# A change to a kernel

A Trainium2 kernel in raw Bass. Each change is traced through the code before it is run; then its result is given, and at the end why.

## The inputs

From the reference program:

~~~python
D_MODEL = 1024
BATCH = 1
SEQ = 256
DEPTH = 2
GRID_W = 64
CTX_LEN = 256
CHUNK = 64
SHORT_CONV = 3
GLA_HEADS = 4
GLA_DK = 128
GLA_DV = 256
GLA_GATE_RANK = 16
GLA_GATE_TAU = 16.0
SSD_HEADS = 16
SSD_HEADDIM = 64
SSD_STATE = 128
SSD_GROUPS = 2
DT_MIN = 0.001
DT_MAX = 0.1
CONF_CH = D_MODEL
CONF_KERNEL = 31
GDN_HEADS = 8
GDN_DK = 128
GDN_DV = 128
N_EXPERTS = 16
EC_CAPACITY = 2
EXPERT_FF = D_MODEL
GLA_QK = GLA_HEADS * GLA_DK
GLA_V = GLA_HEADS * GLA_DV
SSD_INNER = SSD_HEADS * SSD_HEADDIM
SSD_BC = SSD_GROUPS * SSD_STATE
GDN_QK = GDN_HEADS * GDN_DK
GDN_V = GDN_HEADS * GDN_DV
AB_SPLITS = (GLA_QK, GLA_QK, GLA_V, GLA_V, 2 * GLA_GATE_RANK, SSD_INNER, SSD_INNER, SSD_BC, SSD_BC, 2 * SSD_HEADS)
IN_AB = 2 * GLA_QK + 2 * GLA_V + 2 * GLA_GATE_RANK + 2 * SSD_INNER + 2 * SSD_BC + 2 * SSD_HEADS
AB_MIX = GLA_V + SSD_INNER
CD_SPLITS = (CONF_CH, CONF_CH, GDN_QK, GDN_QK, GDN_V, GDN_V, 2 * GDN_HEADS, 2 * GDN_HEADS)
CD_MIX = CONF_CH + GDN_V
~~~

The reference program's inputs, by name, type and shape:

~~~text
x: float32 [1, 256, 1024]
c: float32 [1, 1024]
ctx: float32 [1, 256, 1024]
c_ctx: float32 [1024]
mod_w: float32 [2, 1024, 6144]
mod_b: float32 [2, 6144]
norm1_g: float32 [2, 1024]
norm2_g: float32 [2, 1024]
ab_w_in: float32 [1, 1024, 5696]
ab_b_in: float32 [1, 5696]
ab_w_out: float32 [1, 2048, 1024]
ab_b_out: float32 [1, 1024]
gla_w_gate2: float32 [1, 2, 16, 512]
gla_b_gate2: float32 [1, 2, 512]
gla_norm_g: float32 [1, 1024]
ssd_conv_w: float32 [1, 3, 1536]
ssd_conv_b: float32 [1, 1536]
ssd_dt_bias: float32 [1, 2, 16]
ssd_a_log: float32 [1, 2, 16]
ssd_d: float32 [1, 16]
ssd_norm_g: float32 [1, 1024]
cd_w_in: float32 [1, 1024, 6176]
cd_b_in: float32 [1, 6176]
cd_w_out: float32 [1, 2048, 1024]
cd_b_out: float32 [1, 1024]
conf_dw_w: float32 [1, 31, 1024]
conf_dw_b: float32 [1, 1024]
conf_ln_g: float32 [1, 1024]
conf_ln_b: float32 [1, 1024]
gdn_conv_w: float32 [1, 3, 3072]
gdn_a_log: float32 [1, 2, 8]
gdn_dt_bias: float32 [1, 2, 8]
gdn_norm_g: float32 [1, 1024]
moe_router: float32 [2, 1024, 16]
moe_w1: float32 [2, 16, 1024, 1024]
moe_w3: float32 [2, 16, 1024, 1024]
moe_w2: float32 [2, 16, 1024, 1024]
final_norm_g: float32 [1024]
~~~

## The kernel

This version passes the check below. Parts that the changes do not touch are left out, as marked.

~~~python
from contextlib import ExitStack
import concourse.bass as bass
from concourse import mybir
ALU = mybir.AluOpType
ACT = mybir.ActivationFunctionType
F32 = mybir.dt.float32
I32 = mybir.dt.int32
BF16 = mybir.dt.bfloat16
AX = mybir.AxisListType
P = 128
D = 1024
KD = D // P
SEQ = 256
T = 2 * SEQ
NT = T // P
# ... lines 16 to 23 left out
Q = E // 4
# ... lines 25 to 41 left out
CONF_STEPS = [(0, 7), (7, 13), (13, 19), (19, 25), (25, 31)]
RING = 3
# ... lines 44 to 49 stand in the diff
def expert_loads(layer, gi):
    if gi < RING:
        return [(0, 4)]
    if gi == 12 * Q - 1:
        return [(3, 1)]
    quarters = [q for q in range(4) if (gi, q) not in SPARE[layer]]
    if gi < 3 * RING:
        return [(q, 1) for q in quarters]
    if gi == 12 * Q - 2:
        cut = [q for q in quarters if q % 2 == 0 or ring_place(layer, gi, q) % (4 * RING) == 0]
    else:
        cut = [q for q in quarters if q == 0 or ring_place(layer, gi, q) % (4 * RING) == 0]
    return [(q, end - q) for q, end in zip(cut, cut[1:] + [4])]
def late_loads(layer, gi):
    return sum(q >= 2 for q, n in expert_loads(layer, gi)) if gi == 12 * Q - 2 else 0
# ... lines 65 to 71 stand in the diff
        return [(f"mod{layer}{r}", i, 1) for i in range(2)]
    g = mod(0, 0)
# ... lines 74 to 94 left out
        for n, (stage, i, dmas) in enumerate(self.groups):
# ... lines 96 to 100 left out
def hybrid_backbone(nc, A, out):
    rg = Ring()
    assert tuple(rg.place[rg.first[f"moe{layer}"]] % RING for layer in range(2)) == MOE_SLOT
    with ExitStack() as ctx:
        def sem(name):
            return ctx.enter_context(nc.semaphore(name))
        def sb(name, shape, dt=F32, stack=ctx):
            return stack.enter_context(nc.sbuf_tensor(name, shape, dt))
        bank01 = ctx.enter_context(nc.psum_tensor("bank01", [P, 2, 512], F32))
        bank23 = ctx.enter_context(nc.psum_tensor("bank23", [P, 2, 512], F32))
        ps = [bank01[:, 0, :], bank01[:, 1, :], bank23[:, 0, :], bank23[:, 1, :]] \
# ... lines 112 to 114 left out
        hT = sb("hT", [P, KD, T])
        cols = sb("cols", [P, NCOLS])
        modT = sb("modT", [P, 2, 12, 4, 2])
# ... lines 118 to 125 stand in the diff
        rstd = sb("rstd", [P, T])
        iota1 = sb("iota1", [P, CAP])
# ... lines 128 to 136 left out
        with ExitStack() as st:
            mixA = sb("mixA", [P, 8, T], F32, st)
# ... lines 139 to 160 left out
            with ExitStack() as s2:
# ... lines 162 to 169 left out
                row1 = sb("row1", [P, T], F32, s2)
                sqb = sb("sqb", [P, T], F32, s2)
# ... lines 172 to 179 stand in the diff
                states = [[s_in[:, 0, :], s_in[:, 1, :]], [s_in[:, 2, :], small[:, :]]]
                squared = [sqb[:, :], hT[:, 4, :], hT[:, 5, :], mrow[:, :]]
        with ExitStack() as st:
            xgs = sb("xgs", [P, 2, 2, KD, P], F32, st)
            htok = sb("htok", [P, NT, D], F32, st)
            early = sb("early", [P, 4096], F32, st)
            pick = sb("pick", [P, 2, 2, E * CAP], F32, st)
            pgate = sb("pgate", [P, 2, 2, E * CAP], F32, st)
            gateT = sb("gateT", [P, 2, Q, SEQ], F32, st)
            pickw = sb("pickw", [48, 2, SEQ], F32, st)
            router = rst64[:, 0:KD * 32].rearrange("p (k e) -> p k e", e=32)
            aff = sb("aff", [P, NT, E], F32, st)
            affc = sb("affc", [P, 2, 48], F32, st)
# ... lines 193 to 202 left out
        with ExitStack() as st:
            gluR = sb("gluR", [P, KD, ROWS, PADW], F32, st)
            og = sb("og", [P, KD, SEQ], F32, st)
            k_t = sb("k_t", [P, KD, NT, P], F32, st)
            q_t = sb("q_t", [P, KD, 2, P], F32, st)
            v_t = sb("v_t", [P, KD, NT, P], F32, st)
            wk = sb("wk", [P, 5, T], F32, st)
            gts = sb("gts", [P, 7, NT, 2, 8], F32, st)
            alogx = sb("alogx", [P, 1], F32, st)
            rkq = sb("rkq", [P, KD, 6], F32, st)
            onr = sb("onr", [P, KD, 2], F32, st)
            fmask = sb("fmask", [P, 6, 64], I32, st)
            hmask = sb("hmask", [P, 6, 64], I32, st)
            pmask = sb("pmask", [P, 5, 64], F32, st)
            emask = sb("emask", [P, 2, P], F32, st)
            trim = sb("trim", [P, 2, 64], F32, st)
            id64 = sb("id64", [P, 64], F32, st)
            conf = x[:, :, 0:SEQ]
            wkf = wk[:, :, :].rearrange("p a b -> p (a b)")
            cpad2 = wkf[:, 0:4 * (SEQ + 2)].rearrange("p (a b c) -> p a b c", a=2, b=2)
# ... lines 223 to 254 left out
        stream = [sem(f"stream{i}") for i in range(4)]
# ... lines 256 to 258 left out
        def sg(name):
            if name not in S:
                S[name] = sem(name)
            return S[name]
        block = ctx.enter_context(nc.Block())
        def prime(eng, name):
            for _ in range(2):
                eng.drain().then_inc(sg(name), 1)
        def slot(n):
            return ring[:, rg.place[n] % RING, :, :]
        def ring_quarters(layer, gi, q, n=1):
            at = ring_place(layer, gi, q) % (4 * RING)
            return ring[:, :, :, :].rearrange("p a b n -> p (a b) n")[:, at:at + n, :].rearrange("p b n -> p (b n)")
        def load_experts(sp, first, layer):
# ... lines 273 to 285 left out
            if layer == 0:
                sp.wait_ge(sg("ssd_y"), 8)
# ... lines 288 to 291 left out
                sp.dma_start(hT[:, :, :].rearrange("p k t -> p (k t)"), part(RING, 0, 4096)).then_inc(spare_in, 16)
            else:
# ... lines 294 to 301 left out
                sp.dma_start(hT[:, :, 0:SEQ], part(RING, 0, 2048).rearrange("p (k t) -> p k t", t=SEQ)).then_inc(spare_in, 16)
# ... lines 303 to 310 left out
                sp.dma_start(hT[:, :, SEQ:T], part(RING, 2048, 2048).rearrange("p (k t) -> p k t", t=SEQ)).then_inc(spare_in, 16)
                sp.wait_ge(sg("logits_turned"), 2)
                sp.dma_start(pgate[:, 0, :, :].rearrange("p a c -> p (a c)"), part(RING + 1, 4096, 1024)).then_inc(spare_in, 16)
            for gi in range(RING, 12 * Q):
# ... lines 315 to 317 left out
                for q, n in expert_loads(layer, gi):
                    free(gi, q + n - 1)
                    sp.dma_start(ring_quarters(layer, gi, q, n), part(gi, 2048 * q, 2048 * n)).then_inc(spare_in if gi == last - 1 and q >= 2 else stream[gi % 4], 16)
        def load_group(sp, n, stage, i):
# ... lines 322 to 325 left out
            elif stage in ("gla", "ssd", "cd"):
                w = A["cd_w"] if stage == "cd" else A["ab_w"]
                base, count = {"gla": (0, 25), "ssd": (25, 20), "cd": (0, 49)}[stage]
                m = 1 if stage == "gla" and i == 0 else min(8, count - i)
                sp.dma_start(ring[:, s, :, :].rearrange("p a (b n) -> p (a b) n", b=2)[:, 0:m, :],
                             w[base + i:base + i + m].rearrange("c p n -> p c n")).then_inc(got, 16)
# ... lines 332 to 356 left out
        PLAN = {"gla": plan("gla", AB_GLA, GLA_KINDS, "ab_b", 0), "ssd": plan("ssd", AB_SSD, SSD_KINDS, "ab_b", len(AB_GLA)),
                "cd": plan("cd", CD_ALL, CD_KINDS, "cd_b", 0)}
        PAIRS = [PLAN["gla"][j:j + 2] for j in range(1, 17, 2)] + [PLAN["ssd"][j:j + 2] for j in range(0, 20, 2)]
# ... lines 360 to 411 left out
        def turn_source(p):
            if p["kind"] == "bm":
# ... lines 414 to 418 left out
        conv_turn = [p["turn"] for made in PLAN.values() for p in made if p["conv"] is not None]
        SSD_ITEMS = [(g, d, i) for g in range(2) for i in range(3) for d in range(2)]
# ... lines 421 to 426 stand in the diff
            return ps[2 + 2 * (c % 2) + c // 4][:, 256 * (c // 2 % 2):256 * (c // 2 % 2) + 256]
# ... lines 428 to 435 left out
        def norm_tokens(cw, g):
            n = cw // 4
            return slice(T - cw + n * g, T - cw + n * g + n)
        def h_wait(eng, i, k):
            if i and k >= NORM_ACT:
                eng.wait_ge(sg("h_shifted"), (KD - NORM_ACT) * (i - 1) + k - NORM_ACT + 1)
            else:
                eng.wait_ge(sg("h_ready"), (KD + NORM_ACT * (i - 1) if i else 0) + k + 1)
# ... lines 444 to 448 left out
        def _(sp):
            sp.dma_start(cols[:, :], A["cols"]).then_inc(consts_in, 16)
            sp.dma_start(x[:, :, :], A["xT"].rearrange("(k p) t -> p k t", p=P)).then_inc(consts_in, 16)
            for n, (stage, i, dmas) in enumerate(rg.groups):
                if stage in ("moe0", "moe1"):
                    if i == 0:
                        load_experts(sp, n, int(stage[3]))
                    continue
# ... lines 457 to 462 stand in the diff
                             hT[:, 4 * half:4 * half + 4, SEQ:T]).then_inc(sg("out_written"), 16)
            sp.wait_ge(sg("out_written"), 32)
        @block.tensor
        def _(pe):
# ... lines 467 to 469 left out
            def keep_warm(n, bank):
                for _ in range(n):
                    mm(ps[bank][:, 0:P], ident[:, :], ident[:, :], start=True, stop=True, skip_group_check=True)
            def modulation_rows(layer, r, halves=(0, 1)):
# ... lines 474 to 477 left out
                for kh in halves:
# ... lines 479 to 483 left out
                    for k in range(4):
                        for g in range(4):
                            last = mm(ps[6][32 * g:32 * g + 32, :], act_c[:, 4 * kh + k, :], w[:, g, k, :],
                                      start=(kh == 0 and k == 0), stop=(kh == 1 and k == 3),
                                      tile_position=(0, 32 * g))
# ... lines 489 to 493 left out
            def modulation_turn(layer, r):
# ... lines 495 to 497 left out
                if layer or r:
                    pe.wait_ge(sg("mod_added"), 3 * layer + r)
                for q in range(4):
                    nc.tensor.transpose(ps[7][:, q * P:(q + 1) * P], mrow[:, q * P:(q + 1) * P], ident[:, :])
                pe.drain().then_inc(sg("mod_turned"), 1)
# ... lines 503 to 505 left out
            def cd_between(j):
                if j == 24:
                    gdn_gates()
                if j in CD_HALVES:
                    r, kh = CD_HALVES[j]
                    if (r, kh) == (2, 0):
                        pe.wait_ge(sg("gate_gap"), 2)
# ... lines 513 to 657 left out
            def gla():
# ... lines 659 to 666 left out
                def direction(h, d, more):
# ... lines 668 to 670 left out
                    for c in range(NC):
                        b = 64 * (c % 2)
                        last = mm(gla_kv_at(c), kdt[b:b + 64, c // 2, :],
                                  g_v[b:b + 64, bass.ds(2 * h, 2), c // 2, :], start=True, stop=True, skip_group_check=True,
                                  tile_position=(b, 0))
# ... lines 676 to 685 left out
                    for c in range(NC):
# ... lines 687 to 689 left out
                        last = mm(ps[6 + c // 4][b:b + 64, 256 * (c // 2 % 2):256 * (c // 2 % 2) + 256],
                                  QG[n % 3][:, 64 * c:64 * c + 64], sS[:, c, :], start=False, stop=True, skip_group_check=True,
                                  tile_position=(0, b))
# ... lines 693 to 711 left out
            def ssd_gates():
                pe.wait_ge(sg("turn_copied"), counts_ssd)
                pe.wait_ge(sg("conv_silu"), 12)
                for g in range(2):
                    for t in range(NT):
                        tt = slice(t * P, (t + 1) * P)
                        last = mm(ps[4 + g][:, tt], bmc[:, g, tt], cmc[:, g, tt], start=True, stop=True, skip_group_check=True)
                    last.then_inc(sg("ssd_cb"), 1)
                pe.wait_ge(sg("gate_cums"), 1)
                pe.wait_ge(sg("pair_out"), summed(4 * len(PAIRS)))
                for t in range(NT):
                    nc.tensor.transpose(ps[0][:, t * P:(t + 1) * P], dtc[:, t * P:(t + 1) * P], ident[:, :])
                    nc.tensor.transpose(ps[1][:, t * P:(t + 1) * P], ac[:, t * P:(t + 1) * P], ident[:, :])
# ... lines 725 to 748 stand in the diff
                    if v:
                        pe.wait_ge(sg("ssd_ws"), v)
                    mm(ps[6], bm_t[:, g, ssd_order(d, i), :], wv[v % 2], start=True, stop=True).then_inc(sg("kv"), 1)
                def item_inter(v):
                    g, d, i = SSD_ITEMS[v]
                    pe.wait_ge(sg("ssd_state"), v + 1)
                    mm(ps[6], cmc[:, g, tiles[ssd_order(d, i + 1)]], states[d][i % 2], start=True, stop=True).then_inc(sg("ssd_inter"), 1)
                def item_add(v):
                    g, d, i = SSD_ITEMS[v]
# ... lines 758 to 760 left out
                    for c in range(4):
                        last = mm(ps[c][:, tiles[ssd_order(d, i + 1)]], ws[v % 2][:, c * P:(c + 1) * P], ident[:, :],
                                  start=(v % 6 == 0), stop=True, skip_group_check=True)
                    last.then_inc(sg("ssd_acc"), 1)
                def outputs(k, q):
# ... lines 766 to 771 left out
                    for n in range(3 * q, 3 * q + 3):
                        kind, t = n // 4, n % 4
                        if kind and t == 0:
# ... lines 775 to 781 stand in the diff
                        last.then_inc(sg("ssd_y"), 1)
# ... lines 783 to 793 stand in the diff
                        item_add(SSD_ACC[z])
                    outputs(k, q)
                    if z - 1 in SSD_KV:
                        item_inter(SSD_KV[z - 1])
# ... lines 798 to 801 left out
            def gdn_gates():
                pe.wait_ge(sg("gate_cums"), 2)
                pe.wait_ge(sg("mod_added"), 5)
                for t in range(NT):
                    nc.tensor.transpose(ps[7][:, t * P:(t + 1) * P], gcb[:, t * P:(t + 1) * P], ident[:, :])
                mm(ps[6][:, 0:256], ones[:, :], albuf2, start=True, stop=True).then_inc(sg("gate_cums_turned"), 1)
            def gdn():
                tiles = [slice(t * P, (t + 1) * P) for t in range(NT)]
# ... lines 810 to 968 left out
                def fill(it, n):
# ... lines 970 to 1055 left out
            def out_projection_ab():
                def product(v, n):
                    bank, half, k0, right, start = {1: (0, 0, 0, [mixA[:, k, 0:SEQ] for k in range(8)], True),
# ... lines 1059 to 1109 left out
            def route(layer, streams):
                tiles = [t for t in range(NT) if t // 2 in streams]
# ... lines 1112 to 1133 left out
                nc.tensor.transpose(ps[3][:, 0:P], lgT, ident[:, :]).then_inc(sg("logits_turned"), 1)
# ... lines 1135 to 1149 left out
            def experts(layer, streams):
# ... lines 1151 to 1184 left out
                def product(q, gi, kh, lhs, banks, ks=range(4)):
# ... lines 1186 to 1191 left out
                    for k in ks:
# ... lines 1193 to 1196 left out
                        if expert_loads(layer, g) and k == expert_loads(layer, g)[0][0]:
                            if g < RING:
                                pe.wait_ge(landed[n % RING], rg.landed[n])
                            else:
                                pe.wait_ge(stream[g % 4], stream_landed(layer, g))
                        for s in streams:
                            for j in range(4):
                                last = mm(ps[banks + s][32 * j:32 * j + 32, :], lhs[s][:, 4 * kh + k, 32 * j:32 * j + 32],
                                          piece(g, k, j), start=(kh == 0 and k == 0), stop=(kh == 1 and k == 3),
                                          tile_position=(0, 32 * j))
# ... lines 1207 to 1333 left out
        def _(act):
# ... lines 1335 to 1337 left out
            def modulation(layer, r):
                act.wait_ge(sg("mod_rows"), 3 * layer + r + 1)
                if 3 * layer + r:
                    act.wait_ge(sg("mod_turned"), 3 * layer + r)
                act.drain()
                A_(mrow[:, :], ps[6][:, :], ACT.Copy).then_inc(sg("mod_row_copied"), 1)
            def norm(i, layer, which, cw):
                if i == 0:
                    act.wait_ge(consts_in, 48)
                    for k in range(KD // 2):
                        A_(hT[:, k, T - cw:T], x[:, k, T - cw:T], ACT.Square).then_inc(sg("norm_squared"), 1)
# ... lines 1349 to 1366 left out
            def gla_exps(n):
# ... lines 1368 to 1374 left out
                A_(K1[d], K1[d], ACT.Exp, scale=1.0 / 16).then_inc(sg("gla_exps"), 1)
            def gla_logits(n):
                h, d = n // 2, n % 2
                act.wait_ge(sg("gla_gz"), n + 1)
                A_(gz, ps[6 + n % 2][:, :], ACT.Identity, bias=col("gla_bg", 4 * d + h)).then_inc(sg("gla_z"), 1)
            def gla_softplus(n):
# ... lines 1381 to 1385 left out
                A_(gl, gu, ACT.Ln, bias=1.0).then_inc(sg("gla_lnz"), 1)
# ... lines 1387 to 1392 left out
            def finish_conv(p, dest, conv_bias):
# ... lines 1394 to 1396 left out
                A_(to, conv_sum(p)[:, p["c0"]:T], ACT.Silu, bias=conv_bias(p)).then_inc(sg("conv_silu"), 1)
# ... lines 1398 to 1409 left out
            def project_gla(dest):
                p = PLAN["gla"][0]
                act.wait_ge(sg("proj_done"), 1)
                A_(dest(p), ps[0][:, :], ACT.Identity, bias=p["bias"]).then_inc(sg("proj_evacuated"), 1)
# ... lines 1414 to 1430 left out
            def project_ssd(dest, conv_bias):
                def finish(u):
                    for p in PAIRS[u] if u >= GLA_PAIRS else []:
                        if p["how"] == "conv":
                            finish_conv(p, dest, conv_bias)
                for u in range(GLA_PAIRS, len(PAIRS)):
                    copy_part(u, 0)
# ... lines 1438 to 1447 stand in the diff
                for j, p in enumerate(made):
                    bank, c0 = ps[p["no"] % 4], p["c0"]
                    act.wait_ge(sg("proj_done"), p["no"] + 1 - 4 * len(PAIRS))
                    if p["how"] == "conv":
# ... lines 1452 to 1457 left out
                        A_(conv_pad(p)[:, s0:2, 1:SEQ + 1], bank[:, c0:T].rearrange("p (s t) -> p s t", t=SEQ), ACT.Identity,
                           bias=p["bias"]).then_inc(sg("proj_evacuated"), 1)
                        act.drain().then_inc(sg("conv_in"), 1)
                    elif p["how"] in ("gate", "glu"):
# ... lines 1462 to 1464 left out
                        A_(gsig[i % 2] if p["how"] == "gate" else gval[i % 2], bank[:, SEQ:T],
                           ACT.Sigmoid if p["how"] == "gate" else ACT.Identity, bias=p["bias"]).then_inc(sg("proj_evacuated"), 1)
                        if p["how"] == "glu":
                            act.drain().then_inc(sg("glu_in"), 1)
                    else:
                        A_(dest(p), bank[:, c0:T], ACT.Silu if p["how"] == "silu" else ACT.Identity,
                           bias=p["bias"]).then_inc(sg("proj_evacuated"), 1)
# ... lines 1472 to 1480 left out
            def gate_softplus(j):
                if j + 1 in CD_HALVES and CD_HALVES[j + 1][1] == 1:
                    modulation(1, CD_HALVES[j + 1][0])
                if j in CD_HALVES and CD_HALVES[j][1] == 1:
                    act.wait_ge(sg("mod_turned"), 3 + CD_HALVES[j][0] + 1)
                if j == 30:
                    act.wait_ge(sg("gate_gap"), 2)
                    A_(egl2, egl2, ACT.Exp)
                    A_(negc, gcT, ACT.Exp)
                    A_(ekd, ekd, ACT.Exp).then_inc(sg("gate_exps"), 1)
# ... lines 1491 to 1500 left out
                if j == 6:
                    act.wait_ge(sg("sp_abs"), 2)
                    A_(alogx[0:64, :], cols[0:64, COL_AT["gdn_alog"]:COL_AT["gdn_alog"] + 1], ACT.Exp)
                    A_(g_u[0:64, :], g_u[0:64, :], ACT.Exp, scale=-1.0).then_inc(sg("sp_u"), 1)
# ... lines 1505 to 1507 left out
            def gdn():
# ... lines 1509 to 1529 left out
                def decay(n, d):
# ... lines 1531 to 1538 left out
                    A_(e, e, ACT.Exp, scale=-1.0).then_inc(sg("gdn_E"), 1)
# ... lines 1540 to 1603 left out
                for k in range(KD):
                    act.wait_ge(sg("conf_scaled"), k + 1)
                    A_(conf[:, k, :], conf[:, k, :], ACT.Silu, bias=col("conf_bb", k), scale=col("conf_g", k)).then_inc(sg("conf_done"), 1)
# ... lines 1607 to 1624 left out
            def route(layer, streams):
                n = 2 * len(streams)
                for m in range(2 * n):
# ... lines 1628 to 1630 left out
                    if m == 1:
                        act.wait_ge(sg("logits_shifted"), layer + 1)
                        A_(aff[:, NT - n:NT, :], aff[:, NT - n:NT, :], ACT.Exp).then_inc(sg("aff_exp"), 1)
            def experts(layer, streams):
# ... lines 1635 to 1676 left out
                for dt in range(KD):
                    act.wait_ge(sg("moe_added"), 8 * (Q * layer + Q - 1) + dt + 1)
                    A_(hT[:, dt, cc], x[:, dt, cc], ACT.Square).then_inc(sg("norm_squared"), 1)
            def ssd_softplus(j):
                if j == 6:
                    act.wait_ge(sg("sp_abs"), 1)
                    A_(alog_e[64:128, :], cols[64:128, COL_AT["ssd_alog"]:COL_AT["ssd_alog"] + 1], ACT.Exp)
                    A_(sp_u[64:128, :], sp_u[64:128, :], ACT.Exp, scale=-1.0).then_inc(sg("sp_u"), 1)
# ... lines 1685 to 1687 left out
            def ssd_gates():
                act.wait_ge(sg("gate_gap"), 1)
                A_(albuf[:, :, :], albuf[:, :, :], ACT.Ln)
# ... lines 1691 to 1709 stand in the diff
                        act.wait_ge(sg("ssd_sums"), c - 3)
                    A_(squared[c % 4], zmix[:, c, :], ACT.Square).then_inc(sg("ssd_squares"), 1)
# ... lines 1712 to 1763 left out
            act.dma_start(dsk[:, :], A["ssd_d"].broadcast_to([P, SH])).then_inc(consts_in, 16)
# ... lines 1765 to 1769 left out
            act.dma_start(vbias[:, :, :].rearrange("p e c -> p (e c)"), A["gla_bv"].broadcast_to([P, 8 * P])).then_inc(consts_in, 16)
# ... lines 1771 to 1798 left out
        def _(dve):
            V = nc.vector
            def modulation(layer, r):
                dve.wait_ge(sg("mod_turned"), 3 * layer + r + 1)
                src = ps[7][:, :].rearrange("p (q g s) -> p g q s", q=4, g=4)[:, :, :, 0:2]
                bias = col(f"mod_b{layer}", 16 * r, 16).rearrange("p (g q) -> p g q", g=4).unsqueeze(3).broadcast_to([P, 4, 4, 2])
                V.tensor_tensor(modT[:, layer, 4 * r:4 * r + 4, :, :], src, bias, ALU.add)
                dve.drain().then_inc(sg("mod_added"), 1)
# ... lines 1807 to 1811 left out
            def squares(cw):
                for k in range(KD // 2, KD):
                    xk = x[:, k, T - cw:T]
                    V.tensor_tensor(hT[:, k, T - cw:T], xk, xk, ALU.mult).then_inc(sg("norm_squares2"), 1)
# ... lines 1816 to 1822 left out
            def norm(i, cw):
# ... lines 1824 to 1827 left out
                for k in range(KD):
                    V.tensor_tensor(hT[:, k, c0:T], x[:, k, c0:T], norm_bank(i)[:, 0:cw], ALU.mult).then_inc(sg("norm_scaled"), 1)
# ... lines 1830 to 1882 left out
            def pair_sum(u, n, dest):
# ... lines 1884 to 1889 left out
                V.scalar_tensor_tensor(to, pair_banks(u)[bank], p["bias"], src, ALU.add, ALU.add).then_inc(sg("pair_out"), 1)
# ... lines 1891 to 1977 left out
            def gate_softplus(j):
# ... lines 1979 to 1981 left out
                if j == 25:
# ... lines 1983 to 1989 left out
                    V.tensor_tensor(ekd, egl2, gcT, ALU.subtract).then_inc(sg("gate_gap"), 1)
# ... lines 1991 to 2012 left out
                if j == 20:
# ... lines 2014 to 2020 left out
                    last.then_inc(sg("gate_cums"), 1)
# ... lines 2022 to 2033 left out
            def gdn():
                tiles = [slice(t * P, (t + 1) * P) for t in range(NT)]
# ... lines 2036 to 2038 left out
                def keys(n):
# ... lines 2040 to 2045 left out
                    V.tensor_tensor(k_t[:, n, :, :], k_t[:, n, :, :],
                                    skT[:, :, 0, n:n + 1].broadcast_to([P, NT, P]), ALU.mult).then_inc(sg("gdn_Kt"), 1)
# ... lines 2048 to 2052 left out
                def level(p, l):
# ... lines 2054 to 2057 left out
                    for mask, to, name in ((hmask, Hb[(l + 1) % 3], "gdn_H"), (fmask, Fb[p % 2], "gdn_F")):
                        V.copy_predicated(to, mask[:, l, :].unsqueeze(1).unsqueeze(1).broadcast_to([P, 2, NT, 64]), P4).then_inc(sg(name), 1)
# ... lines 2060 to 2070 left out
                def near(n, d):
# ... lines 2072 to 2075 left out
                    dve.wait_ge(sg("gdn_EM"), n + 1)
# ... lines 2077 to 2176 left out
                for g in range(4):
                    og2 = q_t[:, 2 * g:2 * g + 2, :, :]
                    V.tensor_tensor(og2, og2, onr[:, 2 * g:2 * g + 2, :].unsqueeze(3).broadcast_to([P, 2, 2, P]), ALU.mult).then_inc(sg("head_normed"), 1)
# ... lines 2180 to 2223 left out
            def out_projection(layer, streams, bias):
# ... lines 2225 to 2228 left out
                for c in range(8):
# ... lines 2230 to 2233 left out
                    V.tensor_tensor(hT[:, c, cc], x[:, c, cc], x[:, c, cc], ALU.mult).then_inc(sg("norm_squared"), 1)
# ... lines 2235 to 2345 left out
            def ssd_softplus():
                rows = slice(64, 128)
# ... lines 2348 to 2350 left out
                V.tensor_tensor_scan(ac[64:96, :], rst128[64:96, :], sp_w[64:96, :], 0.0, ALU.mult, ALU.add)
                V.tensor_tensor_scan(ac[96:128, ::-1], rst128[96:128, :], sp_w[96:128, ::-1], 0.0, ALU.mult, ALU.add)
            def ssd_sums():
                dve.drain()
                for t in range(NT):
                    for d in range(2):
                        e = t * P + edge(d)
# ... lines 2358 to 2366 stand in the diff
                V.tensor_scalar(albuf[:, :, :], ps[0][:, :].rearrange("p (t r) -> p t r", t=NT)[:, :, 64:128], TINY, None, ALU.add)
                dve.drain()
                V.tensor_tensor(dtw[:, :, :], ps[2][:, 0:256].rearrange("p (t r) -> p t r", t=NT), acT[:, :, :], ALU.subtract).then_inc(sg("gate_gap"), 1)
                dve.wait_ge(sg("gate_exps"), 1)
                V.tensor_tensor(nacT[:, :, :], albuf[:, :, :], acT[:, :, :], ALU.subtract)
                V.tensor_tensor(dtw[:, :, :], dtw[:, :, :], dtT[:, :, :], ALU.mult).then_inc(sg("ssd_weights"), 1)
                modulation(0, 2)
            def ssd():
                def over(v, g, d, t):
                    r0 = 32 * d + 8 * g
                    return v[:, t, r0:r0 + 8].rearrange("p (c a) -> p c a", a=2).unsqueeze(3).broadcast_to([P, 4, 2, 64])
                def matrices(k, hp):
                    if k >= 8:
                        return
# ... lines 2381 to 2387 stand in the diff
                    if v >= 4:
                        dve.wait_ge(sg("ssd_inter"), v - 3)
# ... lines 2390 to 2397 left out
                def item_scale(v):
                    g, d, i = SSD_ITEMS[v]
# ... lines 2400 to 2403 left out
                def gate(c):
                    dve.wait_ge(sg("ssd_acc"), 6 * (c // 4 + 1))
                    dve.wait_ge(sg("ssd_y"), c + 1)
# ... lines 2407 to 2416 left out
                    dve.drain().then_inc(sg("head_mixed"), 1)
                for z in range(-4, 33):
                    k, q = z // 4, z % 4
                    for c in SSD_EVAC.get(z, []):
                        gate(c)
                    if z in SSD_KV:
                        item_state(SSD_KV[z])
                    if q in (1, 2):
                        matrices(k + 1, q - 1)
                    if z - 1 in SSD_KV:
                        item_scale(SSD_KV[z - 1])
# ... lines 2428 to 2431 left out
            def gla():
                def direction(n):
# ... lines 2434 to 2436 left out
                    V.copy_predicated(attm[:, d, :, :], m_gla[:, d:d + 1, :].broadcast_to([P, NT, P]),
# ... lines 2438 to 2506 left out
        def _(pool):
            G = nc.gpsimd
# ... lines 2509 to 2516 stand in the diff
            G.iota(iota1[:, :], [[1, CAP]], base=1, channel_multiplier=0, allow_small_or_imprecise_dtypes=True)
            pool.drain()
            G.memset(rst64[:, :].rearrange("p (c j) -> p c j", j=CH)[:, :, 0:1], 0.0)
# ... lines 2520 to 2531 stand in the diff
            G.memset(m_gla[0:64, :, 64:128], 0)
            G.memset(m_gla[64:128, :, 0:64], 0)
            pool.drain().then_inc(consts_made, 1)
            def mix_weights(u):
                wa, wb = [weights(p) for p in PAIRS[u]]
# ... lines 2537 to 2556 left out
            def mix_out():
                for v, n in OUT_MIX:
                    wa, wb = out_weights(2 * v), out_weights(2 * v + 1)
                    a11, a12, a21, a22 = wa[:, 0:8, :], wa[:, 8:16, :], wb[:, 0:8, :], wb[:, 8:16, :]
                    if n == 0:
                        pool.wait_ge(sg("ssd_y"), 8)
# ... lines 2563 to 2581 left out
            def gla_values():
                pool.wait_ge(consts_in, 80)
                for p in PLAN["gla"]:
                    if p["how"] == "token":
                        pool.wait_ge(sg("proj_evacuated"), p["no"] + 1)
                        e = slice(4 * (p["i"] // NT), 4 * (p["i"] // NT) + 4)
                        v = g_v[:, e, p["i"] % NT, :]
                        G.tensor_tensor(v, v, vbias[:, e, :], ALU.add).then_inc(sg("weights_mixed"), 1)
            def ssd():
# ... lines 2591 to 2601 stand in the diff
                        skip_blocks(1)
                    if v >= 2:
                        pool.wait_ge(sg("kv"), 2 * GH + v - 1)
# ... lines 2605 to 2610 stand in the diff
                G.memset(emask[:, :, :], 1.0)
                pool.drain()
                for d in range(2):
                    sign = 1 - 2 * d
                    G.affine_select(out=emask[:, d, :], in_=emask[:, d, :], compare_op=ALU.is_ge, fill=0.0, base=0,
                                    pattern=[[sign, P]], channel_multiplier=-sign)
                pool.drain()
                for r in (slice(0, 64), slice(64, 128)):
                    G.tensor_copy(trim[r, :, :], emask[r, :, r])
                    G.tensor_copy(id64[r, :], ident[r, r])
                    G.tensor_copy(prev[r, :], ident[r, r])
                    pool.drain()
                for l in range(6):
                    b = 2 << l
# ... lines 2625 to 2627 left out
                    G.affine_select(out=v, in_=v, compare_op=ALU.is_ge, fill=0.0, base=0, pattern=[[-b, P // b], [0, b]], channel_multiplier=1)
                    pool.drain()
                    G.affine_select(out=v, in_=v, compare_op=ALU.is_ge, fill=0.0, base=b - 1, pattern=[[b, P // b], [0, b]], channel_multiplier=-1)
                    pool.drain()
                    for r in (slice(0, 64), slice(64, 128)):
# ... lines 2633 to 2652 left out
            def gdn():
# ... lines 2654 to 2658 left out
                pool.wait_ge(sg("gate_gap"), 2)
# ... lines 2660 to 2671 left out
                def values(p, d):
# ... lines 2673 to 2677 left out
                    last = G.tensor_tensor(to, v_t[:, p, :, :], sT[:, :, d, p:p + 1].broadcast_to([P, NT, P]), ALU.mult)
                    if d == 0:
                        last.then_inc(sg("gdn_vt"), 1)
                def masked_decay(n):
                    if n >= KD:
                        return
                    pool.wait_ge(sg("gdn_E"), 2 * n + 2)
                    if n >= 3:
                        pool.wait_ge(sg("gdn_O"), n - 2)
                    G.tensor_tensor(aqk[n % 3].rearrange("p (d t c) -> p d t c", d=2, t=2), ES[n % 2][:, :, 2:4, :],
                                    emask[:, :, :].unsqueeze(2).broadcast_to([P, 2, 2, P]), ALU.mult).then_inc(sg("gdn_EM"), 1)
                def decayed_queries(n):
                    if n >= KD:
                        return
                    pool.wait_ge(sg("gdn_kc"), 3 * n + 3)
                    q = qcs[n % 3].rearrange("p (d c) -> p d c", d=2)
                    G.tensor_tensor(q, q, qc.unsqueeze(1).broadcast_to([P, 2, SEQ]), ALU.mult).then_inc(sg("gdn_qcs"), 1)
                def near_blocks(p):
# ... lines 2696 to 2701 left out
                    for hf, r in enumerate((slice(0, 64), slice(64, 128))):
                        G.tensor_tensor(Yt[r, :, :, r], Fb[p % 2][r, ::(1, -1)[hf], :, :], trim[r, :, :].unsqueeze(2).broadcast_to([64, 2, NT, 64]), ALU.mult)
# ... lines 2704 to 2726 left out
def pack_columns(np, a):
# ... lines 2728 to 2731 left out
    def tiles(vec, order, place):
        for j, (kind, i) in enumerate(order):
# ... lines 2734 to 2778 left out
    for j, (kind, i) in enumerate(order):
# ... lines 2780 to 2829 left out
~~~

## The check

Each version is built for the chip and then run in the instruction-level simulator with its race detector on. The run must end, and the outputs must be finite and agree with the reference within bounds. A version can fail by a data race, a semaphore race, a deadlock, NaN or inf, wrong values, a read of memory that it has not written, or a refusal by the build. The simulator fills memory that was never written with NaN and refuses most reads of bytes that still belong to an earlier tile.

## Change 1, to the kernel above

~~~diff
--- before.py
+++ after.py
@@ -44,6 +44,7 @@
 CD_HALVES = {9: (1, 0), 18: (1, 1), 28: (2, 0), 32: (2, 1)}
 SPARE = {0: [(RING, 0), (RING, 1)], 1: [(RING, q) for q in range(4)] + [(RING + 1, q) for q in range(3)]}
 MOE_SLOT = (2, 2)
+ROW_LOADS = 128
 EARLY = [(12 * Q - 1, 0), (12 * Q - 1, 1)]
 def ring_place(layer, gi, q):
     return 4 * MOE_SLOT[layer] + 4 * gi + q - sum(s < (gi, q) for s in SPARE[layer] + EARLY)
@@ -65,7 +66,7 @@
 def spare_landed(layer, late):
     return 16 * (1 + layer * (late_loads(0, 12 * Q - 2) + 11) + late * late_loads(layer, 12 * Q - 2))
 def stream_landed(layer, gi):
-    return 16 * sum(len(expert_loads(m, g)) - late_loads(m, g) for m in range(layer + 1) for g in range(RING, 12 * Q)
+    return ROW_LOADS + 16 * sum(len(expert_loads(m, g)) - late_loads(m, g) for m in range(layer + 1) for g in range(RING, 12 * Q)
                     if g % 4 == gi % 4 and (m < layer or g <= gi))
 def weight_groups():
     def mod(layer, r):
@@ -118,8 +119,6 @@
         afac = sb("afac", [P, 2, 2, KD, 2])
         ident = sb("ident", [P, P])
         ones = sb("ones", [P, P])
-        m_far = sb("m_far", [P, 2, P], BF16)
-        identb = sb("identb", [P, P], BF16)
         rst64 = sb("rst64", [P, T])
         rst128 = sb("rst128", [P, T])
         small = sb("small", [P, T])
@@ -172,8 +171,9 @@
                 dtT, acT, dtw, cdec, eal, albuf, nacT = [sb(f"ssd_g{i}", [P, NT, 64], F32, s2) for i in range(7)]
                 alog_e = sb("alog_e", [P, 1], F32, s2)
                 dtc, ac, sp_w, sp_l, sp_z, sp_u = [x[:, i, :] for i in range(6)]
-                cbs = [x[:, 6, :], x[:, 7, :]]
-                mats = [x[:, i, :] for i in (0, 2, 3, 4, 5)] + [row1[:, :], hT[:, 6, :], hT[:, 7, :]]
+                mats = [x[:, i, :] for i in (2, 3, 4, 5)] + [row1[:, :], hT[:, 6, :], hT[:, 7, :], x[:, 0, :]] \
+                    + [x[:, 1, :], x[:, 6, :], x[:, 7, :], sqb[:, :]]
+                kept_rows = nc.dram_tensor("ssd_rows", (64, T), F32, kind="Internal").ap()
                 dskI = hT[:, 0:4, :].rearrange("p a (b c) -> p (a b) c", c=P)
                 wv = [mrow[:, :], rstd[:, :]]
                 ws = [hT[:, 4, :], hT[:, 5, :]]
@@ -421,6 +421,11 @@
         SSD_KV = {z: v for v, z in enumerate([-4, -2, 0, 2, 4, 6, 13, 15, 17, 19, 21, 23])}
         SSD_ACC = {z: v for v, z in enumerate([-2, 0, 2, 4, 6, 8, 16, 17, 19, 21, 23, 25])}
         SSD_EVAC = {9: [0], 10: [1], 12: [2], 16: [3], 26: [4], 27: [5], 28: [6], 32: [7]}
+        def load_rows(eng, k):
+            for hp in range(2):
+                for d in range(2):
+                    r = 32 * d + 2 * k + hp
+                    eng.dma_start(mats[(4 * k + 2 * hp + d) % 12], kept_rows[r:r + 1, :].broadcast_to([P, T])).then_inc(stream[k % 4], 16)
         def ssd_order(d, i):
             return (1, 0, 3, 2)[i] if d else i
         def gla_kv_at(c):
@@ -457,6 +462,10 @@
                 if n >= RING:
                     sp.wait_ge(w_used, n - RING + 1)
                 load_group(sp, n, stage, i)
+                if (stage, i) == ("mod10", 0):
+                    for k in range(3, 8):
+                        sp.wait_ge(sg("ssd_y"), k - 2)
+                        load_rows(sp, k)
             for half in range(2):
                 sp.wait_ge(sg("out_ready"), half + 1)
                 sp.dma_start(out.rearrange("(k p) t -> p k t", p=P)[:, 4 * half:4 * half + 4, :],
@@ -725,24 +734,6 @@
                 mm(ps[2][:, 0:256], ones[:, :], albuf[:, :, :], start=True, stop=True).then_inc(sg("gate_cums_turned"), 1)
             def ssd():
                 tiles = [slice(t * P, (t + 1) * P) for t in range(NT)]
-                def spreads(k, hp):
-                    if k >= 8:
-                        return
-                    if k == 0 and hp == 0:
-                        pe.wait_ge(sg("ssd_weights"), 1)
-                    for d in range(2):
-                        u = 4 * k + 2 * hp + d
-                        if u >= 3:
-                            pe.wait_ge(sg("ssd_decay"), u - 2)
-                        elif u == 2:
-                            pe.wait_ge(sg("mod_added"), 3)
-                        r = slice(64 + 32 * d, 96 + 32 * d)
-                        mm(ps[(4, 5, 7)[u % 3]], ident[r, 64 + 32 * d + 2 * k + hp:65 + 32 * d + 2 * k + hp].broadcast_to([32, P]), ac[r, :],
-                           start=True, stop=False, tile_position=(64 + 32 * d, 0))
-                    for d in range(2):
-                        u = 4 * k + 2 * hp + d
-                        mm(ps[(4, 5, 7)[u % 3]].rearrange("p (t i) -> p t i", t=NT), identb[:, :], m_far[:, d:d + 1, :].broadcast_to([P, NT, P]),
-                           start=False, stop=True).then_inc(sg("ssd_bc"), 1)
                 def item_kv(v):
                     g, d, i = SSD_ITEMS[v]
                     pe.wait_ge(sg("ssd_wv"), v + 1)
@@ -775,7 +766,7 @@
                             pe.wait_ge(sg("ssd_mat"), 4 * k + 2 + kind)
                         for hp in range(2):
                             half = slice(64 * hp, 64 * hp + 64)
-                            right = mats[(4 * k + 2 * hp + kind - 1) % 8][:, tiles[t]] if kind else dskI[:, 2 * k + hp, :]
+                            right = mats[(4 * k + 2 * hp + kind - 1) % 12][:, tiles[t]] if kind else dskI[:, 2 * k + hp, :]
                             last = mm(ps[k % 4][half, tiles[t]], xs_t[:, k, t, half], right, start=False, stop=True,
                                       skip_group_check=True, tile_position=(0, 64 * hp))
                     if q == 3:
@@ -783,11 +774,8 @@
                 def square_sum(c):
                     pe.wait_ge(sg("ssd_squares"), c + 1)
                     mm(ps[6 if c < 4 else 4], ones[:, :], squared[c % 4], start=(c % 4 == 0), stop=(c % 4 == 3)).then_inc(sg("ssd_sums"), 1)
-                pe.wait_ge(sg("ssd_cbm"), 2)
                 for z in range(-4, 32):
                     k, q = z // 4, z % 4
-                    if q < 2:
-                        spreads(k + 1, q)
                     if z in SSD_KV:
                         item_kv(SSD_KV[z])
                     if z in SSD_ACC:
@@ -1438,10 +1426,15 @@
                     finish(u - 1)
                     if PAIRS[u - 1][0]["kind"] == "z":
                         silu_pair(u - 1, dest)
+                    if u == len(PAIRS) - 1:
+                        act.wait_ge(sg("gate_cums"), 1)
+                        act.dma_start(kept_rows[:, :], ac[64:128, :]).then_inc(sg("ssd_rows_kept"), 16)
                     copy_part(u, 1)
                     copy_part(u, 2)
                     copy_part(u, 3)
                     ssd_softplus(u - GLA_PAIRS)
+                act.wait_ge(sg("ssd_rows_kept"), 16)
+                load_rows(act, 0)
                 silu_pair(len(PAIRS) - 1, dest)
             def project(made, dest, conv_bias=None, between=None):
                 waiting = None
@@ -1691,19 +1684,18 @@
                 A_(eal[:, :, :], ps[2][:, 0:256].rearrange("p (t r) -> p t r", t=NT), ACT.Exp)
                 A_(cdec[:, :, :], acT[:, :, :], ACT.Exp)
                 A_(dtw[:, :, :], dtw[:, :, :], ACT.Exp).then_inc(sg("gate_exps"), 1)
+                load_rows(act, 1)
+                load_rows(act, 2)
                 modulation(0, 2)
             def ssd():
-                for k in range(8):
-                    for hp in range(2):
-                        for d in range(2):
-                            u, r = 4 * k + 2 * hp + d, 32 * d + 2 * k + hp
-                            act.wait_ge(sg("ssd_bc"), u + 1)
-                            if k >= 2:
-                                act.wait_ge(sg("ssd_y"), k - 1)
-                            for t in range(NT):
-                                last = A_(mats[u % 8][:, t * P:t * P + P], ps[(4, 5, 7)[u % 3]][:, t * P:t * P + P], ACT.Exp,
-                                          bias=nacT[:, t, r:r + 1])
-                            last.then_inc(sg("ssd_decay"), 1)
+                act.wait_ge(sg("ssd_weights"), 1)
+                for u in range(32):
+                    k, hp, d = u // 4, u // 2 % 2, u % 2
+                    act.wait_ge(sg("ssd_masked"), u + 1)
+                    for t in range(NT):
+                        m = mats[u % 12][:, t * P:t * P + P]
+                        last = A_(m, m, ACT.Exp, bias=nacT[:, t, 32 * d + 2 * k + hp:32 * d + 2 * k + hp + 1])
+                    last.then_inc(sg("ssd_decay"), 1)
                 def square(c):
                     act.wait_ge(sg("ssd_gated"), c + 1)
                     if c >= 4:
@@ -2358,9 +2350,6 @@
                         last = V.tensor_scalar(albuf[:, t, 32 * d:32 * d + 32], ident[:, 64 + 32 * d:96 + 32 * d], ac[:, e:e + 1], None, ALU.mult)
                 last.then_inc(sg("gate_cums"), 1)
             def ssd_gates():
-                for g in range(2):
-                    dve.wait_ge(sg("ssd_cb"), g + 1)
-                    V.tensor_copy(cbs[g], ps[4 + g]).then_inc(sg("ssd_cbm"), 1)
                 dve.wait_ge(sg("gate_cums_turned"), 1)
                 V.tensor_copy(dtT[:, :, :], ps[0][:, :].rearrange("p (t r) -> p t r", t=NT)[:, :, 64:128])
                 V.tensor_copy(acT[:, :, :], ps[1][:, :].rearrange("p (t r) -> p t r", t=NT)[:, :, 64:128])
@@ -2381,7 +2370,7 @@
                     for d in range(2):
                         u = 4 * k + 2 * hp + d
                         dve.wait_ge(sg("ssd_decay"), u + 1)
-                        V.tensor_tensor(mats[u % 8], mats[u % 8], cbs[k // 4], ALU.mult).then_inc(sg("ssd_mat"), 1)
+                        V.tensor_tensor(mats[u % 12], mats[u % 12], ps[4 + k // 4], ALU.mult).then_inc(sg("ssd_mat"), 1)
                 def item_state(v):
                     g, d, i = SSD_ITEMS[v]
                     new, old = states[d][i % 2], states[d][1 - i % 2]
@@ -2509,8 +2498,6 @@
             G.memset(act_c[:, :, :], 0.0)
             G.memset(ident[:, :], 0.0)
             G.memset(ones[:, :], 1.0)
-            G.memset(identb[:, :], 0.0)
-            G.memset(m_far[:, :, :], 0.0)
             G.memset(m_gla[:, :, :], 1)
             G.memset(rst64[:, :], 1.0)
             G.memset(rst128[:, :], 1.0)
@@ -2520,12 +2507,8 @@
             G.memset(rst128[:, :].rearrange("p (c j) -> p c j", j=P)[:, :, 0:1], 0.0)
             G.affine_select(out=ident[:, :], in_=ident[:, :], compare_op=ALU.not_equal, fill=1.0, base=0,
                             pattern=[[-1, P]], channel_multiplier=1)
-            G.affine_select(out=identb[:, :], in_=identb[:, :], compare_op=ALU.not_equal, fill=1.0, base=0,
-                            pattern=[[-1, P]], channel_multiplier=1)
             for d in range(2):
                 sign = 1 - 2 * d
-                G.affine_select(out=m_far[:, d, :], in_=m_far[:, d, :], compare_op=ALU.is_ge, fill=-1e30, base=0,
-                                pattern=[[sign, P]], channel_multiplier=-sign)
                 G.affine_select(out=m_gla[:, d, :], in_=m_gla[:, d, :], compare_op=ALU.is_ge, fill=0, base=0,
                                 pattern=[[sign, P]], channel_multiplier=-sign)
             pool.drain()
@@ -2591,11 +2574,19 @@
                 def skip_blocks(g):
                     G.tensor_tensor(dskI[:, 8 * g:8 * g + 8, :], ident[:, :].unsqueeze(1).broadcast_to([P, 8, P]),
                                     dsk[:, 8 * g:8 * g + 8].unsqueeze(2).broadcast_to([P, 8, P]), ALU.mult).then_inc(sg("ssd_skip"), 1)
-                pool.wait_ge(sg("gate_gap"), 1)
-                pool.wait_ge(sg("ssd_weights"), 1)
-                pool.wait_ge(sg("mod_turned"), 3)
-                for v, (g, d, i) in enumerate(SSD_ITEMS):
+                def masked(u):
+                    if u % 4 == 0:
+                        pool.wait_ge(stream[u // 4 % 4], 64 * (u // 16 + 1))
+                    sign = 1 - 2 * (u % 2)
+                    m = mats[u % 12].rearrange("p (t i) -> p t i", t=NT)
+                    G.affine_select(out=m, in_=m, compare_op=ALU.is_ge, fill=-1e30, base=0,
+                                    pattern=[[0, NT], [sign, P]], channel_multiplier=-sign).then_inc(sg("ssd_masked"), 1)
+                def item(v):
+                    g, d, i = SSD_ITEMS[v]
                     t, r0 = ssd_order(d, i), 32 * d + 8 * g
+                    if v == 0:
+                        pool.wait_ge(sg("ssd_weights"), 1)
+                        pool.wait_ge(sg("mod_turned"), 3)
                     if v == 2:
                         skip_blocks(0)
                     if v == 6:
@@ -2605,6 +2596,10 @@
                     G.tensor_tensor(heads(wv[v % 2]), xs_t[:, 4 * g:4 * g + 4, t, :].rearrange("p c (a b) -> p c a b", a=2),
                                     dtw[:, t, r0:r0 + 8].rearrange("p (c a) -> p c a", a=2).unsqueeze(3).broadcast_to([P, 4, 2, 64]),
                                     ALU.mult).then_inc(sg("ssd_wv"), 1)
+                for z in range(-8, 24):
+                    if z + 3 in SSD_KV:
+                        item(SSD_KV[z + 3])
+                    masked(z + 8)
             def gdn_masks():
                 at = gts[:, :, :, :, :].rearrange("p i t d h -> p (i t d h)")
                 blk, near, prev, m = at[:, 0:P], at[:, P:P + 64], at[:, P + 64:P + 128], at[:, P + 128:P + 192]
~~~

### Trace

1. Hunks in order.
 - `ROW_LOADS = 128` is added and enters `stream_landed`.
 - `m_far` and `identb` go.
 - `mats` grows from 8 to 12 slots: 0..3 = x2..x5, 4 = row1, 5 and 6 = hT6 and hT7, 7 = x0, 8 = x1, 9 and 10 = x6 and x7, 11 = sqb. `cbs` goes, and DRAM `kept_rows` (64, T) appears.
 - `load_rows` posts four broadcast DMAs on `stream[k % 4]`. SP issues k = 3..7 at group ("mod10", 0).
 - PE loses `spreads` and its waits, and `outputs` uses modulo 12.
 - ACT stores `ac[64:128]`, then loads k = 0, 1, 2. Its decays become in-place Exp.
 - DVE loses the `cbs` copies and multiplies by `ps[4 + k // 4]`.
 - Pool loses the memsets and gains `masked`, interleaved with `item`.

2. Stream counts. Each k gives 4 x 16 = 64, and k and k+4 share a semaphore, so each ends at 128 = `ROW_LOADS`. The addition in `stream_landed` stands outside the sum. Pool waits `64 * (u // 16 + 1)`: 64 for u = 0..12 and 128 for u = 16..28. Could k = 4 increments satisfy the wait for k = 0? Load 4 follows `ssd_y >= 2`, and output 0 itself needs load 0 landed. All four DMAs of a k are waited on as a full total, which respects the rule that partial DMA counts prove nothing (the Trainium skill, "DMA: Bandwidth & Descriptors"). The layer 0 expert loads follow `ssd_y` 8.

3. Store and first reads. ACT waits `gate_cums` 1, which is on the last `tensor_scalar` of `ssd_sums`, after `dve.drain()` and both scans of `ac`. The store posts 16 on `ssd_rows_kept`, and ACT waits for 16 before `load_rows(act, 0)`. Loads 1 and 2 follow on the same engine. Loads 3 and up on SP follow `ssd_y >= 1`, which depends on load 0. Row r = 32d + 2k + hp matches the removed selector row 64 + 32d + 2k + hp. The largest is r = 47, inside 64.

4. Can the ACT wait on `gate_cums` hang? It sits at u = 17, after `copy_part(u, 0)` and before parts 1..3. If DVE computed the sums only after pair 17's later parts, ACT and DVE would block each other. The DVE call order is left out. `ssd_gates` on PE waits `gate_cums` before the full `pair_out`, which agrees with sums made earlier but does not prove it.

5. Former tenants of the slots.
 - Load 0 covers x2..x5 (sp_w, sp_l, sp_z, sp_u). The last shown reader is the scan of sp_w, before `gate_cums`.
 - Load 1 covers row1, hT6, hT7 and x0. Load 2 covers x1, x6, x7 and sqb. Both follow ACT's `gate_gap` wait. DVE posts that after `gate_cums_turned`, which PE issues after transposing `dtc` (x0) and `ac` (x1) and after waiting for the projection sums. PE completes matmuls in program order.
 - The DRAM store had already finished reading x1. Nothing now writes x6 or x7 as `cbs`. Earlier users of row1 and sqb are in omitted lines.

6. Slot reuse. Load 3 writes slots 0..3 after `ssd_y >= 1`, which ends the reads of k = 0. Load 5 writes 8..11 after `ssd_y >= 3`, ending k = 2. Load 7 writes 4..7 after `ssd_y >= 5`, ending k = 4. Modulo 12 appears on Pool, ACT, DVE and PE alike.

7. Masking. The removed `m_far` held 0 or -1e30 with pattern `[[sign, P]]` and multiplier `-sign`; `masked` applies the same condition with `[0, NT]` in front. Exp of -1e30 plus a bias gives 0, as before. Operands are SBUF only, so Pool is legal. ACT waits `ssd_masked` u+1 and once `ssd_weights`, posted after `nacT` was written.

8. PSUM. `ssd_gates` puts the products in ps[4] and ps[5]. DVE reads them after `gate_cums_turned`, a later PE increment, so dropping the `ssd_cb` wait loses nothing. Do other writers hit those banks? Item matmuls use ps[6], additions and outputs use 0..3, and modulation uses 6 and 7. `square_sum` uses ps[4] only for c >= 4. That follows gate(4) at DVE z = 26, after `matrices(3, .)`, the last reader of ps[4], at z = 9 and 10. One PSUM input per `tensor_tensor` is allowed.

9. Removed waits. `ssd_cbm` guarded overwriting banks 4 and 5, which ends. `mod_added` 3 guarded bank 7, unused now in this loop. `ssd_weights` on PE is covered because item 0 waits it on Pool before `ssd_wv`. That covers ps[0..2] too: DVE's copies and ACT's `eal` precede `ssd_weights`. Pool's `mod_turned` 3 remains before writing mrow. Pool's `gate_gap` is implied by `ssd_weights`.

10. Loop cycle. Pool at z runs masked(z+8). At z = 4k-8 it needs PE's outputs(k-3, 3), at PE z = 4k-9, one step back. DVE `matrices` at z needs u up to 4k+7, Pool step z-3. PE at z needs DVE steps up to about z. For items, v = 2 runs at Pool -3 and needs PE -4; v = 8 runs at 14 and needs PE 13; v = 11 runs at 20 and needs PE 19. Every turn goes backwards in z, so no cycle. SP reaches mod10 only after group n-3 is used; the group order is omitted.

11. New alias: `squared[0]` is sqb, also slot 11. PE reads u = 23 from it in outputs(5, .) at z = 20..23. ACT's square(0) follows decay 31, ordered only behind `ssd_y` 5, that is z = 19, and `ssd_gated` 1. Printed waits alone leave this open. The calls of `square` are omitted. In the version that passes, square(2) writes hT5 = ws[1], read by item_add(11) at PE z = 25. The old last spread was issued earlier in z = 25, before that read, and gate(2) at z = 12 cannot cover it. Some omitted wait therefore reaches PE z = 25 or later by square(2). If it stands before square(0), slot 11 is covered; if only between squares, it is not.

12. Weighing. No printed line fails. The counts, reuse distances, banks and masks all close. The riskiest new access is square(0) writing sqb; an omitted wait probably closes it, and on the printed side PE order places outputs(5, .) before z = 25. Next are the `gate_cums` wait inside the last pair and the mod10 anchor. The forecast is a pass, with a data race on sqb as the leading alternative.

Verdict before the run: it passes the check (chance of passing: 72 in 100).

### Result

The version passed the check. It also gave the right result on a Trainium2 chip.

## Why change 1 passed

A near version produced NaN or inf:

~~~text
NonfiniteError: dt.float32@x_set+1024:[[4096, 128], [1, 128]]_acted has 8124 nonfinite elements, 49.5849609375%
~~~

From that version to this one (the hunks that bear on the fault; 12 others are left out):

~~~diff
--- before.py
+++ after.py
@@ -172,7 +172,7 @@
                 alog_e = sb("alog_e", [P, 1], F32, s2)
                 dtc, ac, sp_w, sp_l, sp_z, sp_u = [x[:, i, :] for i in range(6)]
-                cbs = [[x[:, 6, :], x[:, 7, :]], [ps[7], ps[4]]]
-                mats = [x[:, i, :] for i in (2, 3, 4, 5)] + [row1[:, :], hT[:, 6, :], hT[:, 7, :], x[:, 0, :]]
-                rows_kept = nc.dram_tensor("ssd_rows", (64, T), F32, kind="Internal").ap()
+                mats = [x[:, i, :] for i in (2, 3, 4, 5)] + [row1[:, :], hT[:, 6, :], hT[:, 7, :], x[:, 0, :]] \
+                    + [x[:, 1, :], x[:, 6, :], x[:, 7, :], sqb[:, :]]
+                kept_rows = nc.dram_tensor("ssd_rows", (64, T), F32, kind="Internal").ap()
                 dskI = hT[:, 0:4, :].rearrange("p a (b c) -> p (a b) c", c=P)
                 wv = [mrow[:, :], rstd[:, :]]
@@ -1685,16 +1686,15 @@
                 A_(dtw[:, :, :], dtw[:, :, :], ACT.Exp).then_inc(sg("gate_exps"), 1)
                 load_rows(act, 1)
+                load_rows(act, 2)
                 modulation(0, 2)
             def ssd():
                 act.wait_ge(sg("ssd_weights"), 1)
-                for k in range(8):
-                    act.wait_ge(sg(f"ssd_rows{k % 2}"), 16 * (1 - k % 2) + 64 * (k // 2 + 1))
-                    for hp in range(2):
-                        for d in range(2):
-                            u, r = 4 * k + 2 * hp + d, 32 * d + 2 * k + hp
-                            for t in range(NT):
-                                m = mats[u % 8][:, t * P:t * P + P]
-                                last = A_(m, m, ACT.Exp, bias=nacT[:, t, r:r + 1])
-                            last.then_inc(sg("ssd_decay"), 1)
+                for u in range(32):
+                    k, hp, d = u // 4, u // 2 % 2, u % 2
+                    act.wait_ge(sg("ssd_masked"), u + 1)
+                    for t in range(NT):
+                        m = mats[u % 12][:, t * P:t * P + P]
+                        last = A_(m, m, ACT.Exp, bias=nacT[:, t, 32 * d + 2 * k + hp:32 * d + 2 * k + hp + 1])
+                    last.then_inc(sg("ssd_decay"), 1)
                 def square(c):
                     act.wait_ge(sg("ssd_gated"), c + 1)
@@ -2350,11 +2350,5 @@
                         last = V.tensor_scalar(albuf[:, t, 32 * d:32 * d + 32], ident[:, 64 + 32 * d:96 + 32 * d], ac[:, e:e + 1], None, ALU.mult)
                 last.then_inc(sg("gate_cums"), 1)
-            def masked_products(g):
-                dve.wait_ge(sg("ssd_cb"), g + 1)
-                for d in range(2):
-                    V.tensor_tensor(cbs[g][d].rearrange("p (t i) -> p t i", t=NT), ps[4 + g].rearrange("p (t i) -> p t i", t=NT),
-                                    m_tri[:, d:d + 1, :].broadcast_to([P, NT, P]), ALU.mult)
             def ssd_gates():
-                masked_products(0)
                 dve.wait_ge(sg("gate_cums_turned"), 1)
                 V.tensor_copy(dtT[:, :, :], ps[0][:, :].rearrange("p (t r) -> p t r", t=NT)[:, :, 64:128])
@@ -2377,5 +2371,5 @@
                         u = 4 * k + 2 * hp + d
                         dve.wait_ge(sg("ssd_decay"), u + 1)
-                        V.scalar_tensor_tensor(mats[u % 8], mats[u % 8], 1e30, cbs[k // 4][d], ALU.min, ALU.mult).then_inc(sg("ssd_mat"), 1)
+                        V.tensor_tensor(mats[u % 12], mats[u % 12], ps[4 + k // 4], ALU.mult).then_inc(sg("ssd_mat"), 1)
                 def item_state(v):
                     g, d, i = SSD_ITEMS[v]
@@ -2586,9 +2575,17 @@
                     G.tensor_tensor(dskI[:, 8 * g:8 * g + 8, :], ident[:, :].unsqueeze(1).broadcast_to([P, 8, P]),
                                     dsk[:, 8 * g:8 * g + 8].unsqueeze(2).broadcast_to([P, 8, P]), ALU.mult).then_inc(sg("ssd_skip"), 1)
-                pool.wait_ge(sg("gate_gap"), 1)
-                pool.wait_ge(sg("ssd_weights"), 1)
-                pool.wait_ge(sg("mod_turned"), 3)
-                for v, (g, d, i) in enumerate(SSD_ITEMS):
+                def masked(u):
+                    if u % 4 == 0:
+                        pool.wait_ge(stream[u // 4 % 4], 64 * (u // 16 + 1))
+                    sign = 1 - 2 * (u % 2)
+                    m = mats[u % 12].rearrange("p (t i) -> p t i", t=NT)
+                    G.affine_select(out=m, in_=m, compare_op=ALU.is_ge, fill=-1e30, base=0,
+                                    pattern=[[0, NT], [sign, P]], channel_multiplier=-sign).then_inc(sg("ssd_masked"), 1)
+                def item(v):
+                    g, d, i = SSD_ITEMS[v]
                     t, r0 = ssd_order(d, i), 32 * d + 8 * g
+                    if v == 0:
+                        pool.wait_ge(sg("ssd_weights"), 1)
+                        pool.wait_ge(sg("mod_turned"), 3)
                     if v == 2:
                         skip_blocks(0)
@@ -2600,9 +2597,20 @@
                                     dtw[:, t, r0:r0 + 8].rearrange("p (c a) -> p c a", a=2).unsqueeze(3).broadcast_to([P, 4, 2, 64]),
                                     ALU.mult).then_inc(sg("ssd_wv"), 1)
+                for z in range(-8, 24):
+                    if z + 3 in SSD_KV:
+                        item(SSD_KV[z + 3])
+                    masked(z + 8)
             def gdn_masks():
                 at = gts[:, :, :, :, :].rearrange("p i t d h -> p (i t d h)")
                 blk, near, prev, m = at[:, 0:P], at[:, P:P + 64], at[:, P + 64:P + 128], at[:, P + 128:P + 192]
+                G.memset(emask[:, :, :], 1.0)
+                pool.drain()
+                for d in range(2):
+                    sign = 1 - 2 * d
+                    G.affine_select(out=emask[:, d, :], in_=emask[:, d, :], compare_op=ALU.is_ge, fill=0.0, base=0,
+                                    pattern=[[sign, P]], channel_multiplier=-sign)
+                pool.drain()
                 for r in (slice(0, 64), slice(64, 128)):
-                    G.tensor_copy(trim[r, :, :], m_tri[r, :, r])
+                    G.tensor_copy(trim[r, :, :], emask[r, :, r])
                     G.tensor_copy(id64[r, :], ident[r, r])
                     G.tensor_copy(prev[r, :], ident[r, r])
~~~

The easiest place to break was the order of mask and exponential. `kept_rows` is broadcast to all partitions, so each tile holds both triangles. In the wrong one the difference of cumulative gates has the wrong sign, and its exponential can exceed fp32 range.

The near version ran `A_(m, m, ACT.Exp, ...)` on the raw row. Only afterwards did it apply `ALU.min` with 1e30 and a product whose triangle was zero. The message names offset 1024 in rows of 4096, which is `x[:, 2, 0:128]`, so `mats[0]` at t = 0. It counts 8124 of 16384 values, against 128·127/2 = 8128 in a strict triangle. The clamp would have repaired the values, but the run stopped at the activation's own output.

Here `masked(u)` writes `fill=-1e30` there first. ACT passes `act.wait_ge(sg("ssd_masked"), u + 1)` before Exp, which then gives 0, and DVE multiplies finite numbers by `ps[4 + k // 4]`.

The deciding rule comes from the message: a nonfinite activation output fails even if a later instruction would remove it. That the wrong triangle overflows is read from the code and the count.

The trace in hindsight. The forecast was right. Step 7 decided it: same condition as `m_far`, fill before Exp, ordered by `ssd_masked`. It did not say that leaving the triangle unmasked until after Exp would overflow.

Step 11 is false in "PE reads u = 23 from it in outputs(5, .) at z = 20..23". Index 23 needs kind = 2 and hp = 1, so n = 8..11, which run at z = 22 and 23.

The recounted stream totals, slot reuse, bank uses and Pool/PE steps hold. Steps 4, 5, 10 and 11 rested partly on left-out lines: the DVE call order, earlier users of row1 and sqb, the group order, the calls of `square`. The simulator pass settles these for the simulator, without showing which line orders `squared[0]`; the correct chip result is one good run.

To carry over. When a causal mask moves relative to an exponential, check that the wrong triangle cannot overflow in the Exp, for example because it is filled with a large negative number before the Exp reads it: once it overflows, a clamp or zero product afterwards does not save a run whose checker tests each activation output.
